# A change to a kernel

A Trainium2 kernel in raw Bass. Each change is traced through the code before it is run; then its result is given, and at the end why.

## The inputs

From the reference program:

~~~python
D_MODEL = 1024
BATCH = 1
SEQ = 512
DEPTH = 1
HEAD_DIM = 64
N_DIFF_HEADS = 4
DIFF_V_DIM = 2 * HEAD_DIM
N_SB_HEADS = 8
DIFF_QK_WIDTH = N_DIFF_HEADS * 2 * HEAD_DIM
DIFF_V_WIDTH = N_DIFF_HEADS * DIFF_V_DIM
SB_WIDTH = N_SB_HEADS * HEAD_DIM
MIX_WIDTH = DIFF_V_WIDTH + SB_WIDTH
QKV_WIDTH = 2 * DIFF_QK_WIDTH + DIFF_V_WIDTH + 3 * SB_WIDTH
QKV_SPLITS = (DIFF_QK_WIDTH, 2 * DIFF_QK_WIDTH, 2 * DIFF_QK_WIDTH + DIFF_V_WIDTH,
              2 * DIFF_QK_WIDTH + DIFF_V_WIDTH + SB_WIDTH,
              2 * DIFF_QK_WIDTH + DIFF_V_WIDTH + 2 * SB_WIDTH)
D_FF = 2816
CONV_WIDTH = 3
N_BUCKETS = 32
MAX_DISTANCE = 128
Q_BLOCK = 128
RMS_EPS = 1e-6
GRID_W = 64
CTX_LEN = 256
N_Q_HEADS = 8
N_KV_HEADS = 2
GROUP = N_Q_HEADS // N_KV_HEADS
WINDOW = 128
BLOCK = 128
ROPE_THETA = 10000.0
N_FOURIER_GROUPS = 4
FOURIER_GROUP_CH = 128
FOURIER_W = N_FOURIER_GROUPS * FOURIER_GROUP_CH
Q_W = N_Q_HEADS * HEAD_DIM
KV_W = N_KV_HEADS * HEAD_DIM
EPS = 1e-6
NEG = -1e30
def setup_inputs(seed=0):
    out = dict(first_inputs(seed))
    for name, value in second_inputs(seed + 1).items():
        if name != "x":
            out[name + "_2"] = value
    return out
def setup_inputs(seed=0):
    import zlib
    import numpy as np
    out = dict(_drawn_inputs(seed))
    spreads = {}
    factors = {'lambda_q1': 3.856,
     'lambda_k1': 2.799,
     'lambda_q2': 23.482,
     'conv_b': 6.78,
     'ctx_2': 3.563,
     'b_mod_2': 6.204,
     'g_pre1_2': 6.377,
     'g_post1_2': 6.934,
     'g_pre2_2': 4.413,
     'g_post2_2': 6.575,
     'sink_2': 8.0,
     'conv_b_2': 42.199}
    for name, (base, spread) in spreads.items():
        noise = np.random.default_rng([zlib.crc32(name.encode()), seed]).standard_normal(out[name].shape)
        drawn = base * np.exp(spread * noise) if base else spread * noise
        out[name] = __import__('jax').numpy.asarray(drawn.astype(out[name].dtype))
    for name, factor in factors.items():
        out[name] = (out[name] * factor).astype(out[name].dtype)
    return out
~~~

## The kernel

This version passes the check below. Parts that the changes do not touch are left out, as marked.

~~~python
import math
import numpy as np
import concourse.bass as bass
from concourse import mybir
T = 512
D = 1024
NF = 22
EPS = 1e-6
LAM_INIT = 0.2
NEG = -1e30
ZCAP = 320.0
SBNEG = -1e5
# ... lines 13 to 24 left out
_CC = [("ident", 128), ("ones", 128), ("tri", 128), ("blk", 128), ("sbmask", 512), ("mlow", 128), ("mhigh", 128),
# ... lines 26 to 32 left out
NS = 5
# ... lines 34 to 36 left out
_STREAM = [("w_oa", 4), ("w_ob", 4), ("w_up", 44), ("w_down", 22), ("w_k2", 1), ("w_q2", 3), ("w_v2", 1), ("w_q3", 1), ("w_f2", 4), ("w_g2", 16), ("w_dft", 2),
           ("w_p", 8), ("w_out2", 8), ("w_up2", 44), ("w_down2", 22)]
CH = {n: i for i, n in enumerate(_FIRST)}
_at = len(_FIRST)
for _n, _w in _STREAM:
    CH[_n] = _at
    _at += _w
NCHUNK = _at
def build(nc, a, out):
# ... lines 46 to 49 left out
    for name, size in [("H", 32768), ("A", 49152), ("M", 32768), ("X", 16384), ("W", 40960), ("P", 12288),
# ... lines 51 to 58 left out
    X = at("X", "X", 0, [128, 8, T])
    raw = [at(f"raw{i}", "W", 8192 * i, [128, 1024]) for i in range(NS)]
    wlo = [at(f"wlo{i}", "W", 8192 * i, [128, 1024], f32r) for i in range(NS)]
    whi = [at(f"whi{i}", "W", 8192 * i + 4096, [128, 1024], f32r) for i in range(NS)]
# ... lines 63 to 67 left out
    ones = at("ones", "K", kk + 512, [128, 128])
# ... lines 69 to 86 left out
    G1, G1c, P1, G2, P2 = (small[:, 120 + 8 * i:128 + 8 * i] for i in range(5))
# ... lines 88 to 92 left out
    G_a, G_b, G_c, G_d, G_r, G_s = (at(n, "G", 2048 * i, [128, T])
                                    for i, n in enumerate(("G_a", "G_b", "G_c", "G_d", "G_r", "G_s")))
# ... lines 95 to 103 left out
    QK = {f"{n}{j}": at(f"{n}_{j}", "A", 16384 + 4096 * i + 2048 * j, [128, T])
          for i, n in enumerate(("sq", "sk", "dq", "dk")) for j in range(2)}
# ... lines 106 to 117 left out
    L0 = at("L0", "X", 0, [128, 2, 512])
    L1 = at("L1", "X", 4096, [128, 2, 384])
    L2 = at("L2", "X", 7168, [128, 2, 256])
    L3 = [at(f"L3{i}", "X", 9216 + 1024 * i, [128, 2, 128]) for i in range(2)]
# ... lines 122 to 124 left out
    llo = [at("L0lo", "X", 0, [128, 2, 512], f32r), at("L1lo", "X", 4096, [128, 2, 384], f32r),
           at("L2lo", "X", 7168, [128, 2, 256], f32r),
           [at(f"L3{i}lo", "X", 9216 + 1024 * i, [128, 2, 128], f32r) for i in range(2)]]
    trir = at("trir", "G", 11264, [128, 128], f32r)
    restr = at("restr", "G", 11776, [128, 128], f32r)
    sbr = at("sbr", "X", 11264, [128, T])
    sbt = at("sbt", "X", 13312, [128, T])
    Y_A = at("Y_A", "A", 0, [128, 8, T])
# ... lines 133 to 145 left out
    N_PE = 6
    v_pe = [sq_m[8 + c][:, 0:256] for c in range(N_PE)]
    sq_p = [G_s, G_b, G_a, G_c, G_d, sq_m[0], sq_m[1], sq_m[2]]
    sq_s = [at(f"sq_s{i}", "A", 32768 + 2048 * i, [128, T]) for i in range(8)]
    sq_a = [G_c, G_d, sq_m[0], sq_m[1], sq_m[4], sq_m[5], sq_m[6], sq_m[7]]
    sq_b = [G_c, G_d, *sq_m[8:14]]
# ... lines 152 to 182 left out
    PS = nc.alloc_psum_tensor("PS", [128, 8, T], f32).ap()
# ... lines 184 to 188 left out
    RS = {n: i + 1 for i, n in enumerate(("x", "p0a", "p0b", "s", "ctx", "p1a", "n0a", "p1b", "n0b", "p2a", "p2b", "n1a", "n1b",
                                          "p3a", "p3b"))}
    STAT = {n: i + 1 for i, n in enumerate(("x", "p0a", "p0b", "s", "p1a", "p1b", "p2a", "p2b", "p3a", "p3b"))}
    HALF = {"a": slice(0, 256), "b": slice(256, 512)}
    FULL = slice(0, T)
    SQ_BANK = {(0, "a"): 6, (0, "b"): 4, (1, "a"): 6, (1, "b"): 6}
# ... lines 195 to 197 left out
    PA = {0: 0, 1: 9, 2: 23, 3: 32}
    XN = {0: 0, 1: 16, 2: 32, 3: 48}
# ... lines 200 to 223 left out
    def load_to(e, state, n):
        while state[0] < min(n, NCHUNK):
            i = state[0]
            if i >= NS:
                e.wait_ge(q["w_done"], i - NS + 1)
            if CH["w_oa"] <= i < CH["w_up"]:
                dst, src = raw[i % NS].rearrange("p (o c) -> p o c", o=2), source_o(i)
                e.dma_start(dst[:, :, 0:384], src[0]).then_inc(q[f"raw_o{i % NS}"], 16)
                e.dma_start(dst[:, :, 384:512], src[1]).then_inc(q[f"raw{i % NS}"], 16)
                state[0] += 1
                continue
            if i < 4:
                e.dma_start(raw[i][:, 512:1024], source(i)[:, 512:1024]).then_inc(q[f"raw{i}"], 16)
                state[0] += 1
                continue
            e.dma_start(raw[i % NS], source(i)).then_inc(q[f"raw{i % NS}"], 16)
            state[0] += 1
    def hi_to(e, state, n):
        while state[0] < min(n, NCHUNK):
# ... lines 243 to 248 left out
            e.wait_ge(q[f"raw{i % NS}"], 16 * (i // NS + 1))
            if CH["w_oa"] <= i < CH["w_up"]:
                e.wait_ge(q[f"raw_o{i % NS}"], 16 * ((i - CH["w_oa"]) // NS + 1 + (i % NS < 4)))
            if i - CH["w_dft"] in (0, 1):
                e.activation(parity_first(whi[i % NS]), parity_apart(raw[i % NS]), ACT.Copy).then_inc(q["w_hi"], 1)
            else:
                e.activation(whi[i % NS], raw[i % NS], ACT.Copy).then_inc(q["w_hi"], 1)
            state[0] += 1
    def lo_to(e, state, n):
        while state[0] < min(n, NCHUNK):
# ... lines 259 to 265 left out
            if i - CH["w_dft"] in (0, 1):
                e.tensor_tensor(parity_first(dftlo[i - CH["w_dft"]]), parity_apart(raw[i % NS]),
                                parity_first(whi[i % NS]).bitcast(f32), ALU.subtract).then_inc(q["w_lo"], 1)
            else:
                e.tensor_tensor(wlo[i % NS], raw[i % NS], whi[i % NS].bitcast(f32), ALU.subtract).then_inc(q["w_lo"], 1)
# ... lines 271 to 282 left out
    def wtile(i, k):
        return whi[i % NS][:, 128 * k:128 * k + 128], wlo[i % NS][:, 128 * k:128 * k + 128]
    def whalf(i, j):
        return whi[i % NS][:, 512 * j:512 * j + 512], wlo[i % NS][:, 512 * j:512 * j + 512]
# ... lines 287 to 290 left out
    def products(e, o, lhs, rhs, first, last, own=False):
# ... lines 292 to 379 left out
    def sync_program(e):
        ld = [0]
        def const(name, dst, lo, hi):
            e.dma_start(dst, a["consts"][:, lo:hi]).then_inc(q["l_ones" if name == "ones" else "l_masks"], 16)
# ... lines 384 to 387 left out
        for i in range(1, 4):
            e.dma_start(X[:, 2 * i:2 * i + 2, :], a["x"][:, 2 * i:2 * i + 2, :]).then_inc(q[f"l_x{i}"], 16)
            load_to(e, ld, i)
        load_to(e, ld, 4)
        e.dma_start(vec[:, ng:NV], a["vec"][:, ng:NV]).then_inc(q["l_vec"], 16)
        const("ones", ones, *CCOL["ones"])
        e.dma_start(onehot, a["onehot"]).then_inc(q["l_onehot"], 16)
        load_to(e, ld, 5)
        const("ident", ident, *CCOL["ident"])
        const("tri", tri, *CCOL["tri"])
        const("blk", blk, *CCOL["blk"])
        const("sbmask", sbmask, *CCOL["sbmask"])
        mod_load(e, 0)
        mod_load(e, 1)
        load_to(e, ld, 4 + NS)
        e.wait_ge(q["brow"], 5)
        e.dma_start(a["scratch"], brow).then_inc(q["l_brow"], 16)
        mod_load(e, 2)
        mod_load(e, 3)
        e.wait_ge(q["l_brow"], 16)
        win = bass.AP(tensor=a["scratch"].tensor, offset=127, ap=[[4 * 640 - 1, 128], [640, 4], [1, 512]])
        e.dma_start(BW, win).then_inc(q["l_brow"], 16)
        for t in range(len(HALVES)):
            load_to(e, ld, LEFT[t] + NS)
            for n in range(4, 16):
                if T_MOD_AT[n - 2] == t:
                    mod_load(e, n)
        load_to(e, ld, CH["w_oa"] + 1 + NS)
        e.wait_ge(q["sb_tri"], 16)
        e.wait_ge(q["mix"], HN["sb", 3] + 1)
        e.dma_start(X, a["x"]).then_inc(q["l_xback"], 16)
        load_to(e, ld, CH["w_up"] + NS)
        e.wait_ge(q["w_done"], CH["w_up"])
        e.dma_start(Xc, a["ctx"]).then_inc(q["l_xback"], 16)
        mod_load(e, 16)
        mod_load(e, 17)
        load_to(e, ld, CH["w_down"] + NS)
        for n in range(18, 40):
            load_to(e, ld, CH["w_down"] + D_MOD_AT[n - 2] + NS)
            mod_load(e, n)
        load_to(e, ld, CH["w_q3"])
        e.wait_ge(q["kvc_mm"], 2)
        e.dma_start(bmf, a["consts"][:, CCOL["mlow"][0]:CCOL["mhigh"][1]].rearrange("p (a b) -> p a b", a=2)
                    ).then_inc(q["l_c2"], 16)
        e.dma_start(ccs, a["consts"][:, CCOL["cc"][0]:CCOL["sc"][1]]).then_inc(q["l_c2"], 16)
        e.wait_ge(q["n_lo"], 16)
        e.dma_start(ropeC, a["rope"][:, 0, :]).then_inc(q["l_rope"], 16)
        e.dma_start(ropeS, a["rope"][:, 1, :]).then_inc(q["l_rope"], 16)
        load_to(e, ld, CH["w_p"] + NS)
        e.wait_ge(q["w_done"], CH["w_p"])
        mod_load(e, 40)
        mod_load(e, 41)
        for o, ns in enumerate(((42, 43), (44,), (45, 46), (47,))):
# ... lines 441 to 456 stand in the diff
        def acc_columns(g, bank, at):
            e.wait_ge(q["mod_acc"], MOD_OPS[4 * g + 4])
            for n in range(4):
                for v in range(mod_vectors(g)):
                    last = e.matmul(PS[:, bank, at + 2 * n + v:at + 2 * n + v + 128], mod_sum(g, v)[:, 128 * n:128 * n + 128],
                                    ones, start=True, stop=True)
            last.then_inc(q["mcol"], 1)
        e.wait_ge(q["warm"], 1)
        for _ in range(5):
            e.matmul(PS[:, 7, 0:384], G_r[:, 0:128], G_r[:, 0:384], start=True, stop=True)
        for k in range(0, 4, 2):
            for j in range(4):
                if k == 0:
                    e.wait_ge(q["w_lo_first"], j + 1)
                for i in range(k, k + 2):
                    if j == 0:
                        e.wait_ge(q["h_lo"], i + 1)
                    products(e, PS[:, j, :], wtile(j, i), hx(i), i == 0, False)
        for j in range(4):
            if j == 3:
                e.wait_ge(q["l_ones"], 16)
                e.wait_ge(q["x_acc"], 7)
                e.matmul(PS[:, 7, :], ones, G_s, start=True, stop=True).then_inc(q["stat"], 1)
                e.wait_ge(q["setup"], 4)
                e.matmul(PS[:, 6, 0:2], ones, lprod, start=True, stop=True).then_inc(q["lam_mm"], 1)
            e.wait_ge(q["w_lo"], j + 1)
            for k in range(4, 8):
                if j == 0:
                    e.wait_ge(q["h_lo"], k + 1)
                last = products(e, PS[:, j, :], wtile(j, k), hx(k), False, k == 7)
            last.then_inc(q["w_done"], 1)
        def bias_part(j, o, lo, hi):
            e.matmul(o, tblhi[:, j, :], onehotr[:, lo:hi], start=True, stop=False)
            return e.matmul(o, tbllo[:, j, :], onehotr[:, lo:hi], start=False, stop=True)
        def bias_row(j):
            bias_part(j, PS[:, 4 + j % 2, :], 0, 512).then_inc(q["brow_mm"], 1)
        e.wait_ge(q["setup_act"], 2)
        e.wait_ge(q["tbl_hi"], 2)
        e.wait_ge(q["tbl_lo"], 1)
        for j in range(4):
            last = bias_part(j, PS[:, 6, 128 * j:128 * j + 128], 512, 640)
        last.then_inc(q["brow_mm"], 1)
        bias_row(0)
        bias_row(1)
        e.wait_ge(q["l_masks"], 64)
        e.wait_ge(q["r"], RS["x"])
# ... lines 503 to 530 left out
        def sb_scores(s):
# ... lines 532 to 535 left out
            for h in range(2):
                p = slice(64 * h, 64 * h + 64)
                last = e.matmul(PS[:, h, 0:w], QK[f"sk{j % 2}"][p, 128 * kb:128 * kb + 128],
                                QK[f"sq{j % 2}"][p, 128 * kb:T], start=True, stop=True)
# ... lines 540 to 630 left out
        for t in range(16 + LAG + 4):
# ... lines 632 to 654 left out
            if t == 14:
                e.wait_ge(q["head_q"], HV["d", 1] + 1)
                e.wait_ge(*unit_out(19))
                e.matmul(PS[:, 7, :], ones, dnr, start=True, stop=True).then_inc(q["head_st"], 1)
            elif t % 4 == 2 and t >= 10:
                head_stat(("d", (t - 10) // 4), ones, dnr)
# ... lines 661 to 676 left out
        def post_stat(count, bank, cols):
            e.wait_ge(q["p_acc"], count)
            e.matmul(PS[:, bank, cols], ones, G_s[:, cols], start=True, stop=True).then_inc(q["stat"], 1)
# ... lines 680 to 699 left out
        e.wait_ge(q["r_ln"], RS["p0a"])
# ... lines 701 to 717 left out
        def ctx_sum(c):
            e.wait_ge(q["ctx_sq"], c + 1)
            e.matmul(PS[:, 7, 0:256], ones, G_abcd[2 + c % 2][:, 0:256], start=c == 0,
                     stop=c == 7).then_inc(q["ctx_mm"], 1)
        for n in range(4, 2 * NF):
# ... lines 723 to 727 left out
            if n == 4:
                e.wait_ge(q["s_acc"], 7)
                e.wait_ge(q["head_ln"], 8)
                e.matmul(PS[:, 6, :], ones, sq_s[0], start=True, stop=True).then_inc(q["stat"], 1)
# ... lines 732 to 742 left out
                last = products(e, PS[:, bank, cols], wtile(i, k), hcx(k), k == 0, k == 7)
            last.then_inc(q["kvc_mm"], 1)
        def down(layer, i0, bank_free):
            for f in range(NF - 2):
                e.wait_ge(q["dd_lo"], NF * layer + f + 1)
                e.wait_ge(q["w_lo"], i0 + f + 1)
                for o in (6, 7, 2, 3, 4, 5, 0, 1):
                    if f == 0:
                        e.wait_ge(*bank_free[o])
                    last = products(e, PS[:, o, :], wtile(i0 + f, o), (Dhi[f % 4], Dlo[f % 4]), f == 0, False)
                last.then_inc(q["w_done"], 1)
            post = 2 * layer + 1
            for h in "ab":
                for i, o in enumerate(DN_ORDER):
                    if h == "b":
                        e.wait_ge(q["p_y"], PY[post] + i + 1)
                    for f in (NF - 2, NF - 1):
                        if h == "a" and i == 0:
                            e.wait_ge(q["dd_lo"], NF * layer + f + 1)
                            e.wait_ge(q["w_lo"], i0 + f + 1)
                        last = products(e, PS[:, o, HALF[h]], wtile(i0 + f, o),
                                        (Dhi[f % 4][:, HALF[h]], Dlo[f % 4][:, HALF[h]]), False, f == NF - 1, h == "b")
                        if h == "b" and i == 7:
                            last.then_inc(q["w_done"], 1)
                    if h == "a" or i < 7:
                        last.then_inc(q["dn_o"], 1)
                    if h == "b" and i == 1:
                        e.wait_ge(q["p_yb"], layer + 1)
                        if layer == 0:
                            context_product(CH["w_k2"], 6, HALF["b"])
                        post_stat(PA[post] + 7, 6, HALF["a"])
        e.wait_ge(q["r_ln"], RS["s"])
        down(0, CH["w_down"], [(q["up_u"], 43), (q["up_u"], 44), (q["up_u"], 39), (q["up_u"], 40), (q["up_u"], 41),
                               (q["up_u"], 42), (q["r_ln"], RS["s"]), (q["r_ln"], RS["ctx"])])
        def squares_sum(layer, h, c, sq):
            e.wait_ge(q["sq_a"], 16 * layer + nth(h) + c + 1)
            e.matmul(PS[:, SQ_BANK[layer, h], HALF[h]], ones, sq[c][:, HALF[h]], start=c == 0, stop=c == 7).then_inc(q["sq_mm"], 1)
        def group_half_a(layer, cs, sq):
            for k in range(8):
                e.wait_ge(q["n_lo"], 16 * layer + k + 1)
                for j, c in enumerate(cs):
                    if k == 0:
                        e.wait_ge(q["w_lo"], c + 1)
                    products(e, PS[:, j, HALF["a"]], wtile(c, k), (Hhi[:, k, HALF["a"]], Hlo[:, k, HALF["a"]]), k == 0,
                             k == 7)
                if k == 5:
                    e.wait_ge(q["r_ln"], RS[f"p{layer + 1}b"])
                if layer == 0 and k in (5, 6):
                    squares_sum(layer, "b", 2 * k - 10, sq)
                    squares_sum(layer, "b", 2 * k - 9, sq)
                if layer == 1 and k == 5:
                    for c in range(8):
                        squares_sum(layer, "b", c, sq)
            if layer == 0:
                for c in range(4, 8):
                    squares_sum(layer, "b", c, sq)
        def group_half_b(layer, cs):
            for k in range(5):
                e.wait_ge(q["n_lo"], 16 * layer + 8 + k + 1)
                for j, c in enumerate(cs):
                    products(e, PS[:, j, HALF["b"]], wtile(c, k), (Hhi[:, k, HALF["b"]], Hlo[:, k, HALF["b"]]), k == 0,
                             False)
            for j, c in enumerate(cs):
                for k in range(5, 8):
                    if j == 0:
                        e.wait_ge(q["n_lo"], 16 * layer + 8 + k + 1)
                    last = products(e, PS[:, j, HALF["b"]], wtile(c, k), (Hhi[:, k, HALF["b"]], Hlo[:, k, HALF["b"]]),
                                    False, k == 7)
                last.then_inc(q["w_done"], 1)
        cK, cV = CH["w_k2"], CH["w_v2"]
        e.wait_ge(q["p_y"], PY[1] + 9)
        acc_columns(4, 7, 0)
        acc_columns(5, 7, 8)
        e.wait_ge(q["r_ln"], RS["p1a"])
        for c in range(8):
            squares_sum(0, "a", c, sq_a)
        for g in range(6, 10):
            acc_columns(g, 7, 8 * (g - 4))
        cs = [cK, CH["w_q2"], CH["w_q2"] + 1, CH["w_q2"] + 2]
        e.wait_ge(q["r_ln"], RS["n0a"])
        e.wait_ge(q["p_y"], PY[1] + 15)
        post_stat(PA[1] + 14, 4, HALF["b"])
        group_half_a(0, cs, sq_a)
        context_product(cV, 5, HALF["a"])
        group_half_b(0, cs)
        def v_turn():
            e.wait_ge(q["v2_ev"], 1)
            for i in range(4):
                last = e.transpose(PS[:, 4, 128 * i:128 * i + 128], VT[:, 128 * i:128 * i + 128], ident)
            last.then_inc(q["v2_mm"], 1)
            for i in range(2):
                last = e.transpose(PS[:, 0, 128 * i:128 * i + 128], VCt[:, 128 * i:128 * i + 128], ident)
            last.then_inc(q["v2_mm"], 1)
        e.wait_ge(q["kvc_ev"], 2)
        chunk_product(e, cV, hx, 4)
        e.wait_ge(q["r_ln"], RS["n0b"])
        chunk_product(e, CH["w_q3"], hx, 6)
        half = [0]
        def fill():
            n, i = half[0] // 2, half[0] % 2
            if i == 0:
                if n == 0:
# ... lines 845 to 927 left out
        for g in range(4):
# ... lines 929 to 932 left out
            for r in range(2):
                for i in range(4):
# ... lines 935 to 938 left out
                    w = (parity_first(whi[(CH["w_dft"] + trig) % NS])[:, s, r, :], parity_first(dftlo[trig])[:, s, r, :])
# ... lines 940 to 965 left out
                e.wait_ge(q["g_ev"], 16)
            elif o % 2 == 0:
                e.wait_ge(q["mg_ab"], 10 + o)
            e.wait_ge(q["w_lo"], CH["w_out2"] + o + 1)
            for k in range(8):
                if o == 0:
                    e.wait_ge(q["mg_lo"], k + 1)
                last = products(e, PS[:, OUT_BANK[o], :], wtile(CH["w_out2"] + o, k), (MGhi[:, k, :], MGlo[:, k, :]),
                                k == 0, k == 7)
            last.then_inc(q["w_done"], 1)
        e.wait_ge(q["mg_ab"], 16)
        for h in "ab":
            for o in (6, 7):
                if h == "a":
                    e.wait_ge(q["w_lo"], CH["w_out2"] + o + 1)
                else:
                    e.wait_ge(q["p_y"], PY[2] + o + 1)
                for k in range(8):
                    last = products(e, PS[:, OUT_BANK[o], HALF[h]], wtile(CH["w_out2"] + o, k),
                                    (MGhi[:, k, HALF[h]], MGlo[:, k, HALF[h]]), k == 0, k == 7)
                    if h == "b" and o == 6 and k == 3:
                        e.wait_ge(q["p_y"], PY[2] + 2)
                        post_stat(PA[2] + 7, 7, HALF["a"])
                last.then_inc(q["out2_mm" if h == "a" else "w_done"], 1)
        for c in range(8):
            squares_sum(1, "a", c, sq_b)
            if c == 4:
                post_stat(PA[2] + 9, 7, HALF["b"])
        acc_columns(10, 5, 0)
        acc_columns(11, 5, 8)
        e.wait_ge(q["p_y"], PY[3])
        e.wait_ge(q["r_ln"], RS["n1a"])
        group_half_a(1, range(CH["w_up2"], CH["w_up2"] + 4), sq_b)
        group_half_b(1, range(CH["w_up2"], CH["w_up2"] + 4))
        def up2_free(n):
            return (q["up2_act"], n // 2 + 1) if n % 2 else (q["up2_c"], n + 2)
        for n in range(4, 2 * NF):
            if n >= 6:
                e.wait_ge(*up2_free(n - 6))
            if n == 5:
                e.wait_ge(q["mod"], 6)
            chunk_product(e, CH["w_up2"] + n, hx, n % 6)
        down(1, CH["w_down2"], [up2_free(42), up2_free(43), up2_free(38), up2_free(39), up2_free(40), up2_free(41),
# ... lines 1009 to 1024 stand in the diff
        def split_to(n):
            hi_to(e, hs, n)
        def act(o, i, func, sem, **kw):
            return e.activation(o, i, func, **kw).then_inc(q[sem], 1)
        for c in range(2):
            e.dma_start(X[:, c, :], a["x"][:, c, :]).then_inc(q[f"l_x0{c}"], 16)
        ln_exp(e)
        def scaled_x(c):
            e.wait_ge(q[f"l_x0{c}" if c < 2 else f"l_x{c // 2}"], 16)
            act(Hhi[:, c, :], X[:, c, :], ACT.Identity, "h_hi", scale=vc("g_pre1", c))
        def first_hi(i):
            e.wait_ge(q[f"raw_o{i}"], 16)
            act(whi[i][:, 0:512], raw[i][:, 0:512], ACT.Copy, "w_hi_first")
        first_hi(0)
        e.wait_ge(q["l_gain"], 16)
        scaled_x(0)
        scaled_x(1)
        for i in range(1, 4):
            first_hi(i)
        for c in range(8):
            if c >= 5:
                e.wait_ge(q["x_acc"], c - 4)
            if c < 6:
                scaled_x(c + 2)
                if c in (1, 3, 5):
                    split_to(c // 2 + 1)
            act(G_abcd[c % 4] if c else G_s, X[:, c, :], ACT.Square, "x_sq")
        split_to(5)
        e.wait_ge(q["l_vec"], 16)
        act(csil, vc("c", n=16), ACT.Silu, "setup_act")
        ln_exp(e)
        e.wait_ge(q["tbl"], 4)
        act(tblhi, tbl, ACT.Copy, "tbl_hi")
        e.wait_ge(q["l_onehot"], 16)
        act(onehotr, onehot, ACT.Copy, "tbl_hi")
        e.wait_ge(q["lam_mm"], 1)
        act(lexp, PS[:, 6, 0:2], ACT.Exp, "setup_act")
        split_to(6)
        def rstd(dst, bank, cols, stat, n, norm):
            e.wait_ge(stat, n)
            act(dst, PS[:, bank, cols], ACT.Ln, "r_ln", bias=epsc, scale=1.0 / D)
            e.wait_ge(q["r_ln"], RS[norm])
            act(dst, dst, ACT.Exp, "r", scale=-0.5)
# ... lines 1068 to 1140 left out
        for t in range(16 + LAG + 5):
# ... lines 1142 to 1157 left out
            if t < len(HALVES):
                split_to((LEFT[t - 1] if t else 4) + NS)
# ... lines 1160 to 1182 left out
            if t < len(HALVES):
                split_to(LEFT_0[t] + NS)
        def post_chunk(layer, i, o, bank, cols, acc, sq=None):
            if acc:
                e.wait_ge(q["p_acc"], PA[layer] + acc)
            act((sq or (G_abcd[i % 2] if i else G_s))[:, cols], PS[:, bank, cols], ACT.Square, "p_sq")
            act((Y_M if layer == 2 else Y_A)[:, o, cols], PS[:, bank, cols], ACT.Copy, "p_y")
        def post_rstd(norm, bank, cols):
            rstd(G_r[:, cols], bank, cols, q["stat"], STAT[norm], norm)
        first_heads(7)
        for n, (o, h) in enumerate(O_LAST):
# ... lines 1194 to 1199 left out
            if o >= 3:
                e.wait_ge(q["p_acc"], o - 2)
            act((G_abcd[o % 2] if o else G_s)[:, cols], Y_A[:, o, cols], ACT.Square, "p_sq")
            if (o, h) == (6, "b"):
                post_rstd("p0a", 7, HALF["a"])
        def scaled(h, c):
            e.wait_ge(q["x_new"], nth(h) + c + 1)
            act(Hhi[:, c, HALF[h]], X[:, c, HALF[h]], ACT.Identity, "h_hi", scale=vc("g_pre2", c))
            act(sq_s[c][:, HALF[h]], X[:, c, HALF[h]], ACT.Square, "s_sq")
# ... lines 1209 to 1216 left out
        rstd(G_s, 6, FULL, q["stat"], STAT["s"], "s")
# ... lines 1218 to 1226 left out
        def ctx_step(i):
# ... lines 1228 to 1233 left out
            elif i == 9:
                ln_exp(e)
                rstd(G_r[:, 0:256], 7, HALF["a"], q["ctx_mm"], 8, "ctx")
# ... lines 1237 to 1266 left out
        def down(layer, i0):
# ... lines 1268 to 1275 left out
            for h in "ab":
                for i, o in enumerate(DN_ORDER):
                    if h == "a" and i == 0:
                        e.wait_ge(q["dd_lo"], NF * layer + 8)
                    if h == "b" and i == 0:
                        e.wait_ge(q["p_yb"], layer + 1)
                        act(sq_p[0][:, HALF[h]], Y_A[:, o, HALF[h]], ACT.Square, "p_sq")
# ... lines 1283 to 1290 left out
                    else:
                        post_chunk(post, i, o, o, HALF[h], 0, sq_p[i])
        down(0, CH["w_down"])
        def squared(layer, h, c, sq):
            e.wait_ge(q["x_new"], XN[layer + 1] + nth(h) + c + 1)
            act(sq[c][:, HALF[h]], X[:, c, HALF[h]], ACT.Square, "sq_a")
        def norm_rstd(layer, h):
            rstd(G_r[:, HALF[h]], SQ_BANK[layer, h], HALF[h], q["sq_mm"], 16 * layer + nth(h) + 8, f"n{layer}{h}")
        def normed(layer, h, c, shift):
            e.wait_ge(q["n_v"], 16 * layer + nth(h) + c + 1)
            if c == 0:
                e.wait_ge(q["w_done"], CH["w_k2"] if layer == 0 else CH["w_up2"])
            act(Hhi[:, c, HALF[h]], n_v[layer][c % 3][:, HALF[h]], ACT.Identity, "n_hi", bias=shift)
        for c in range(8):
            squared(0, "a", c, sq_a)
# ... lines 1306 to 1312 left out
        for c in range(8):
            squared(0, "b", c, sq_a)
# ... lines 1315 to 1424 left out
        split_to(CH["w_up2"] + 3)
# ... lines 1426 to 1431 left out
        squared(1, "a", 0, sq_b)
        squared(1, "a", 1, sq_b)
        e.wait_ge(q["w_done"], CH["w_out2"] + 8)
        post_chunk(2, 7, 7, OUT_BANK[7], HALF["b"], 7 - 2)
        for c in range(2, 8):
            if c == 6:
                post_rstd("p2b", 7, HALF["b"])
            squared(1, "a", c, sq_b)
            if c == 4:
                split_to(CH["w_up2"] + 4)
# ... lines 1442 to 1444 left out
        for c in range(8):
            squared(1, "b", c, sq_b)
# ... lines 1447 to 1453 left out
        split_to(CH["w_up2"] + 4 + AHEAD - 1)
        for n in range(2 * NF):
            f = n // 2
            if n >= 4:
                split_to(CH["w_up2"] + n + AHEAD)
            if n in (2 * NF - 5, 2 * NF - 3):
                prep_hi(1, CH["w_down2"], (n - 2 * NF + 5) // 2)
            if n % 2 == 0:
                e.wait_ge(q["w_done"], CH["w_up2"] + n + 1)
# ... lines 1463 to 1470 left out
        for c in range(N_PE):
            e.wait_ge(q["x_pe"], c + 1)
            act(X[:, c, HALF["b"]], PS[:, c, HALF["b"]], ACT.Copy, "x_out")
    def vector_program(e):
# ... lines 1475 to 1481 left out
        def stt(o, x, s1, y, op0, op1, sem):
            return e.scalar_tensor_tensor(o, x, s1, y, op0, op1).then_inc(q[sem], 1)
# ... lines 1484 to 1488 left out
        for c in range(8):
# ... lines 1490 to 1493 left out
            stt(Hlo[:, c, :], X[:, c, :], vc("g_pre1", c), Hhi[:, c, :].bitcast(f32), ALU.mult, ALU.subtract, "h_lo")
# ... lines 1495 to 1505 left out
        for h in range(4):
            ts(tbl[:, h, :], ones[0:33, :], vec[0:33, COL["table"][0] + h:COL["table"][0] + h + 1], 1.0, ALU.mult,
# ... lines 1508 to 1514 left out
        ts(lamc, lamc, LAM_INIT, 1.0, ALU.add, ALU.mult, "setup")
# ... lines 1516 to 1527 left out
        tt(restr, ones, tri, ALU.subtract, "rest")
        e.wait_ge(q["r"], RS["x"])
# ... lines 1530 to 1534 left out
        def sb_logits(s):
# ... lines 1536 to 1541 left out
            stt(Z[s % 2][:, :, 0:w], PS[:, 0:2, 0:w], ZCAP, sbmask[:, None, 0:w].to_broadcast([128, 2, w]), ALU.min,
                ALU.add, "sb_z")
# ... lines 1544 to 1548 left out
        def sb_exponents(s):
# ... lines 1550 to 1552 left out
            stt(z, z, 0.125, PS[:, 2:4, 128 * kb:T], ALU.mult, ALU.subtract, "sb_a")
        def d_logits(s):
# ... lines 1555 to 1561 left out
            stt(l[:, :, 0:n], PS[:, 0:2, 0:n], 0.125, BW[:, h:h + 1, 512 - n:512].to_broadcast([128, 2, n]),
                ALU.mult, ALU.add, "d_l")
            e.wait_ge(q["d_l"], s + 1)
            e.tensor_reduce(dmx[:, s % 4, :], l[:, :, 0:n], AX.X, ALU.max, negate=True).then_inc(q["d_mx"], 1)
        def d_weights(s):
# ... lines 1567 to 1575 left out
            stt(l[:, 0, 0:n], l[:, 0, 0:n], drs[:, g, 0:1], l[:, 1, 0:n], ALU.mult, ALU.subtract, "d_w")
        def head_norm(head, r, v, gain):
            e.wait_ge(q["head_r"], HN[head] + 1)
            stt(v, v, gain, r, ALU.mult, ALU.mult, "head_n")
# ... lines 1580 to 1584 left out
        def mod_part(count):
            for _ in range(count):
# ... lines 1587 to 1594 left out
                if k:
                    e.wait_ge(q["mod_acc"], MOD_OPS[n] + i - nv + 1)
                    stt(o, x, c, o, ALU.mult, ALU.add, "mod_acc")
# ... lines 1598 to 1603 left out
        def mod_add(g, bank, at):
            v = mod_vectors(g)
            e.wait_ge(q["mcol"], g + 1)
            tt(MOD[:, 4 * g:4 * g + 4, 0:v], PS[:, bank, at:at + 8].rearrange("p (j e) -> p j e", e=2)[:, :, 0:v],
               vc("bmod", 4 * g, n=4).unsqueeze(2).to_broadcast([128, 4, v]), ALU.add, "mod")
        def mod_adds(g, h, bank):
            e.wait_ge(q["mcol"], h)
            tt(MOD[:, 4 * g:4 * h, 0], PS[:, bank, 0:8 * (h - g)].rearrange("p (j e) -> p j e", e=2)[:, :, 0],
               vc("bmod", 4 * g, n=4 * (h - g)), ALU.add, "mod")
        for t in range(16 + LAG + 5):
# ... lines 1614 to 1638 left out
            if t < len(HALVES):
                split_to((LEFT[t - 1] if t else 4) + NS)
# ... lines 1641 to 1659 left out
            if t < len(HALVES):
                split_to(LEFT_0[t] + NS)
        def post_sum(layer, n, m, i, cols, sq=None):
            e.wait_ge(q["p_sq"], SQ[layer] + n + 1)
            if m > 1:
                e.wait_ge(q["p_acc"], PA[layer] + m - 1)
            tt(G_s[:, cols], G_s[:, cols], (sq or G_abcd[i % 2])[:, cols], ALU.add, "p_acc")
        def residual(layer, h, c, gains, at=None):
            cols, n = HALF[h] if h else FULL, XN[layer] + nth(h) + c if at is None else at
            v = G_abcd[c % 2][:, cols]
            if c == 0:
                e.wait_ge(q["r"], RS[f"p{layer}{h}"])
            if c >= 2:
                e.wait_ge(q["x_new"], n - 1)
            tt(v, (Y_M if layer == 2 else Y_A)[:, c, cols], G_r[:, cols], ALU.mult, "p_v")
            e.wait_ge(q["p_v"], n + 1)
            stt(X[:, c, cols], v, gains[:, c:c + 1], X[:, c, cols], ALU.mult, ALU.add, "x_new")
        for n, (o, h) in enumerate(O_LAST):
# ... lines 1678 to 1684 left out
            tt(Y_A[:, o, cols], PS[:, o % 5, cols], PART_O[:, o, cols], ALU.add, "p_y")
# ... lines 1686 to 1689 left out
        def scaled_lo(h, c):
            e.wait_ge(q["h_hi"], 8 + nth(h) + c + 1)
            stt(Hlo[:, c, HALF[h]], X[:, c, HALF[h]], vc("g_pre2", c), Hhi[:, c, HALF[h]].bitcast(f32), ALU.mult, ALU.subtract,
                "h_lo")
        e.wait_ge(q["l_xback"], 16)
        for h in "ab":
            for c in range(8):
                residual(0, h, c, vc("g_post1", n=8))
# ... lines 1698 to 1707 left out
        for c in range(1, 8):
# ... lines 1709 to 1712 left out
            tt(sq_s[0], sq_s[0], sq_s[c], ALU.add, "s_acc")
        e.wait_ge(q["mod"], 4)
        stt(G1, MOD[:, 8:16, 0], 1.0, vc("h_pre1", n=8), ALU.add, ALU.mult, "gains")
        stt(G1c, MOD[:, 8:16, 1], 1.0, vc("h_pre1", n=8), ALU.add, ALU.mult, "gains")
# ... lines 1717 to 1720 left out
        def up1_second(n):
# ... lines 1722 to 1725 left out
            stt(dst[:, 2:T], u[:, 0:T - 2], vc("cw", col), dst[:, 2:T], ALU.mult, ALU.add, "up_c")
            e.wait_ge(q["up_c"], 2 * n + 1)
            stt(dst[:, 1:T], u[:, 0:T - 1], vc("cw", 44 + col), dst[:, 1:T], ALU.mult, ALU.add, "up_c")
# ... lines 1729 to 1732 left out
        e.wait_ge(q["r"], RS["s"])
        for n in range(2 * NF):
# ... lines 1735 to 1743 left out
            tt(G_abcd[n % 2], PS[:, n % 6, :], G_s, ALU.mult, "up_u")
# ... lines 1745 to 1747 left out
        def down(layer, i0):
# ... lines 1749 to 1756 left out
            def first_b():
                o = DN_ORDER[0]
                e.wait_ge(q["dn_o"], 15 * layer + 9)
                ts(Y_A[:, o, HALF["b"]], PS[:, o, HALF["b"]], 1.0, 1.0, ALU.mult, ALU.mult, "p_yb")
# ... lines 1761 to 1766 left out
        def down_sums_b(layer, i0, i1):
            for i in range(i0, i1):
                post_sum(2 * layer + 1, 8 + i, 7 + i, i, HALF["b"], sq_p[i])
        down(0, CH["w_down"])
        def normed(layer, h, gains, shift):
            cols, n = HALF[h], 16 * layer + nth(h)
            e.wait_ge(q["r"], RS[f"n{layer}{h}"])
            for c in range(10):
                if c < 8:
                    if c >= 3:
                        e.wait_ge(q["n_lo"], n + c - 2)
                    elif c == 0:
                        e.wait_ge(q["x_new"], XN[layer + 1] + nth(h) + 8)
                        e.wait_ge(q["gains"], 2 if layer == 0 else 4)
                    stt(n_v[layer][c % 3][:, cols], X[:, c, cols], gains[:, c:c + 1], G_r[:, cols], ALU.mult, ALU.mult, "n_v")
                if c > 1:
                    e.wait_ge(q["n_hi"], n + c - 1)
                    stt(Hlo[:, c - 2, cols], n_v[layer][(c - 2) % 3][:, cols], shift(c - 2), Hhi[:, c - 2, cols].bitcast(f32),
                        ALU.add, ALU.subtract, "n_lo")
        down_sums_b(0, 1, 3)
        for c in range(8):
            residual(1, "a", c, vc("g_post2", n=8))
        down_sums_b(0, 3, 8)
        split_to(CH["w_v2"])
        normed(0, "a", G1, lambda c: MOD[:, c, 0:1])
        for c in range(8):
            residual(1, "b", c, vc("g_post2", n=8))
# ... lines 1794 to 1799 left out
        def rope(i, x):
# ... lines 1801 to 1810 left out
            tt(x, x, G_b, ALU.add, "rp")
# ... lines 1812 to 1817 left out
        stt(G2, MOD[:, 32:40, 0], 1.0, vc("h_pre2", n=8), ALU.add, ALU.mult, "gains")
# ... lines 1819 to 1823 left out
        def fold(n):
            e.wait_ge(q["f_t"], n + 1)
            tt(Fs[:, n, 0:256], PS[:, 7, 0:256], Ft[:, n, 256:512], ALU.add, "f_fold")
# ... lines 1827 to 1838 left out
        def a_stats(p):
# ... lines 1840 to 1845 left out
            e.tensor_reduce(amx[:, i, :], flat[:, :, 0:n], AX.X, ALU.max, negate=True).then_inc(q["a_st"], 1)
# ... lines 1847 to 1849 left out
            stt(anm[:, i, :], amx[:, i, :], 0.125, nsk, ALU.mult, ALU.min, "a_st")
            e.wait_ge(q["a_st"], 5 * p + 2)
            tt(ask[:, i, :], anm[:, i, :], sink, ALU.add, "a_st")
        def a_scaled(p):
            n, i = 128 * (a_geom(p)[3] + 2), p % 2
            e.wait_ge(q["a_e"], 3 * p + 3)
            tt(atot[:, i, :], asum[:, i, :], ask[:, i, :], ALU.add, "a_st")
# ... lines 1857 to 1897 left out
        for o in range(8):
# ... lines 1899 to 1916 left out
            tt(u, u, v, ALU.add, "mg_v")
            e.wait_ge(q["mg_hi"], o + 1)
            tt(MGlo[:, o, :], u, MGhi[:, o, :].bitcast(f32), ALU.subtract, "mg_lo")
        for o in range(6):
            mod_part((4, 3, 3, 2, 2, 2)[o])
            split_to(CH["w_out2"] + o + AHEAD)
            if o:
                post_sum(2, o, o, o, FULL)
        split_to(CH["w_up2"] + 3)
        for o in (6, 7):
            post_sum(2, o, o, o, HALF["a"])
        for c in range(8):
            residual(2, "a", c, P1)
            if c == 4:
                for o in (6, 7):
                    post_sum(2, 2 + o, 2 + o, o, HALF["b"])
        split_to(CH["w_up2"] + 4)
        residual(2, "b", 0, P1)
        normed(1, "a", G2, lambda c: MOD[:, 24 + c, 0:1])
        for c in range(1, 8):
            residual(2, "b", c, P1)
        normed(1, "b", G2, lambda c: MOD[:, 24 + c, 0:1])
        mod_adds(10, 12, 5)
        e.wait_ge(q["mod"], 6)
        tt(P2, MOD[:, 40:48, 0], vc("h_post2", n=8), ALU.mult, "gains")
        def up2_second(n):
            f = n // 2
            src, dst = PS[:, n % 6, :], C[f % 4]
            if n % 2 == 0:
                e.wait_ge(q["up2_m"], f + 1)
                stt(dst[:, 1:T], src[:, 0:T - 1], vc("dw", f), dst[:, 1:T], ALU.mult, ALU.add, "up2_c")
                e.wait_ge(q["up2_c"], n + 1)
                stt(dst[:, 0:T - 1], src[:, 1:T], vc("dw", 2 * NF + f), dst[:, 0:T - 1], ALU.mult, ALU.add, "up2_c")
            else:
                e.wait_ge(q["up2_s"], f + 1)
                e.wait_ge(q["w_done"], CH["w_up2"] + n + 1)
                tt(ACTV[:, f, :], src, dst, ALU.mult, "up2_act")
        split_to(CH["w_up2"] + 4 + AHEAD - 1)
        for n in range(2 * NF):
            if n >= 4:
                split_to(CH["w_up2"] + n + AHEAD)
            if n in (2 * NF - 5, 2 * NF - 3):
                prep_lo(1, (n - 2 * NF + 5) // 2)
            if n:
                up2_second(n - 1)
# ... lines 1962 to 1974 stand in the diff
            e.wait_ge(q["x_sq"], c + 1)
            if c > 1:
                e.wait_ge(q["x_acc"], c - 1)
            e.tensor_tensor(G_s, G_s, G_abcd[c % 4], ALU.add).then_inc(q["x_acc"], 1)
        for c in range(8):
            v = G_abcd[2 + c % 2][:, 0:256]
            if c == 0:
                e.wait_ge(q["r"], RS["ctx"])
            if c >= 2:
                e.wait_ge(q["hc_lo"], c - 1)
            e.tensor_tensor(v, Xc[:, c, :], G_r[:, 0:256], ALU.mult).then_inc(q["ctx_v"], 1)
            if c:
                e.wait_ge(q["hc_hi"], c)
                w = G_abcd[2 + (c - 1) % 2][:, 0:256]
                e.tensor_tensor(HClo[:, c - 1, :], w, HChi[:, c - 1, :].bitcast(f32),
                                ALU.subtract).then_inc(q["hc_lo"], 1)
# ... lines 1991 to 1996 stand in the diff
            sync_program(e)
        @block.scalar
        def _(e):
            scalar_program(e)
        @block.vector
        def _(e):
            vector_program(e)
        @block.gpsimd
        def _(e):
            gpsimd_program(e)
        @block.tensor
        def _(e):
            tensor_program(e)
def _shapes_only():
    i = np.arange(128)
    k, q = i[:, None], i[None, :]
    c = np.zeros((128, NC), np.float32)
    def put(name, v):
        c[:, CCOL[name][0]:CCOL[name][1]] = v
    put("ident", np.eye(128))
    put("ones", 1.0)
    put("tri", k >= q)
    put("blk", (k // 64) == (q // 64))
    m = np.zeros((128, 512))
    m[:, :128] = np.where(k < q, 0.0, SBNEG)
    put("sbmask", m)
    put("mlow", np.where(q >= k, 0.0, NEG))
    put("mhigh", np.where(q <= k, 0.0, NEG))
    d = i % 32
    src = np.where(d < 16, i + 16, i - 16)
    put("perm", (i[:, None] == src[None, :]))
    cc = np.outer(i, i) % 128 * (2 * np.pi / 128)
    norm = 1.0 / math.sqrt(512 * 128)
    put("cc", np.cos(cc))
    put("sc", -np.sin(cc))
    rel = 511 - np.arange(640)
    n = np.maximum(rel, 0)
    nf = np.maximum(n, 1).astype(np.float32)
    large = 16 + (np.log(nf / np.float32(16)) / np.float32(math.log(8)) * np.float32(16)).astype(np.int32)
    bucket = np.where(n < 16, n, np.minimum(large, 31))
    onehot = np.zeros((33, 640), np.float32)
    onehot[bucket, np.arange(640)] = 1.0
    onehot[:, rel < 0] = 0.0
# ... lines 2040 to 2053 left out
def kernel(**inputs):
# ... lines 2055 to 2099 left out
    arrays = {
# ... lines 2101 to 2110 left out
        "w_out2": by_out(x["w_out_2"][0]), "w_up2": up2[alt], "w_down2": x["w_down_2"][0].reshape(22, 128, 1024),
# ... lines 2112 to 2124 left out
~~~

## The check

Each version is built for the chip and then run in the instruction-level simulator with its race detector on. The run must end, and the outputs must be finite and agree with the reference within bounds. A version can fail by a data race, a semaphore race, a deadlock, NaN or inf, wrong values, a read of memory that it has not written, or a refusal by the build. The simulator fills memory that was never written with NaN and refuses most reads of bytes that still belong to an earlier tile.

## Change 1, to the kernel above

~~~diff
--- before.py
+++ after.py
@@ -441,16 +441,17 @@
             load_to(e, ld, CH["w_out2"] + o + NS)
             for n in ns:
                 mod_load(e, n)
+        load_to(e, ld, CH["w_up2"] + 12 + NS)
+        e.wait_ge(q["x_new"], XN[3])
+        e.dma_start(out[:, :, HALF["a"]], X[:, :, HALF["a"]]).then_inc(q["l_res"], 16)
         load_to(e, ld, NCHUNK)
-        for c in range(0, 8, 2):
-            e.wait_ge(q["x_new"], XN[3] + c + 2)
-            e.dma_start(out[:, c:c + 2, HALF["a"]], X[:, c:c + 2, HALF["a"]]).then_inc(q["l_out"], 16)
         for c in (0, 2, 6, 4):
             if c < N_PE:
                 e.wait_ge(q["x_out"], c + 2)
             else:
-                e.wait_ge(q["x_new"], XN[3] + 8 + c - N_PE + 2)
+                e.wait_ge(q["x_new"], XN[3] + c - N_PE + 2)
             e.dma_start(out[:, c:c + 2, HALF["b"]], X[:, c:c + 2, HALF["b"]]).then_inc(q["l_out"], 16)
+        e.wait_ge(q["l_res"], 16)
         e.wait_ge(q["l_out"], 128)
         e.nop().then_inc(q["end"], 1)
     def tensor_program(e):
@@ -1009,16 +1010,18 @@
                                 (q["r_ln"], RS["n1b"]), (q["r_ln"], RS["p2b"])])
         e.wait_ge(q["r_ln"], RS["p3a"])
         e.wait_ge(q["p_yb"], 2)
-        for i in range(8):
+        e.wait_ge(q["p_acc"], PA[3] + 7 + 5)
+        e.matmul(PS[:, 6, HALF["b"]], ones, G_s[:, HALF["b"]], start=True, stop=False)
+        for i in (6, 7):
             e.wait_ge(q["p_sq"], SQ[3] + 8 + i + 1)
-            last = e.matmul(PS[:, 6, HALF["b"]], ones, sq_p[i][:, HALF["b"]], start=i == 0, stop=i == 7)
+            last = e.matmul(PS[:, 6, HALF["b"]], ones, sq_p[i][:, HALF["b"]], start=False, stop=i == 7)
         last.then_inc(q["stat"], 1)
         e.wait_ge(q["x_new"], XN[3])
         e.wait_ge(q["p_y"], PY[3] + 15)
         for c in range(N_PE):
             e.matmul(PS[:, c, HALF["b"]], ident, X[:, c, HALF["b"]], start=True, stop=False)
         for c in range(N_PE):
-            e.wait_ge(q["p_w"], c + 1)
+            e.wait_ge(q["p_w"], 8 + c + 1)
             e.matmul(PS[:, c, HALF["b"]], ident, v_pe[c], start=False, stop=True).then_inc(q["x_pe"], 1)
     def scalar_program(e):
         hs = [0]
@@ -1962,13 +1965,22 @@
         up2_second(2 * NF - 1)
         down(1, CH["w_down2"])
         e.wait_ge(q["gains"], 5)
-        for c in range(8):
-            residual(3, "a", c, P2)
+        def update_a(c):
+            y = Y_A[:, c, HALF["a"]]
+            stt(y, y, P2[:, c:c + 1], G_r[:, HALF["a"]], ALU.mult, ALU.mult, "p_w")
+        e.wait_ge(q["r"], RS["p3a"])
+        update_a(0)
+        for c in range(1, 3):
+            down_sums_b(1, c, c + 1)
+            update_a(c)
+        down_sums_b(1, 3, 6)
+        for c in range(3, 8):
+            update_a(c)
         e.wait_ge(q["r"], RS["p3b"])
         for c in range(N_PE):
             stt(v_pe[c], Y_A[:, c, HALF["b"]], P2[:, c:c + 1], G_r[:, HALF["b"]], ALU.mult, ALU.mult, "p_w")
         for c in range(N_PE, 8):
-            residual(3, "b", c, P2, XN[3] + 8 + c - N_PE)
+            residual(3, "b", c, P2, XN[3] + c - N_PE)
     def gpsimd_program(e):
         e.memset(G_r, 0.0).then_inc(q["warm"], 1)
         for c in range(1, 8):
@@ -1991,6 +2003,10 @@
         e.wait_ge(q["hc_hi"], 8)
         e.tensor_tensor(HClo[:, 7, :], G_abcd[3][:, 0:256], HChi[:, 7, :].bitcast(f32),
                         ALU.subtract).then_inc(q["hc_lo"], 1)
+        e.wait_ge(q["l_res"], 16)
+        for c in range(0, 8, 2):
+            e.wait_ge(q["p_w"], c + 2)
+            e.dma_start(out[:, c:c + 2, HALF["a"]], Y_A[:, c:c + 2, HALF["a"]], accum_op=ALU.add).then_inc(q["l_out"], 16)
     with nc.Block() as block:
         @block.sync
         def _(e):
~~~

### Trace

Step 1. The diff in order.
- Sync: a new `load_to(e, ld, CH["w_up2"] + 12 + NS)`, a wait for `x_new` at `XN[3]`, and one store of `X` half a into `out` on `l_res`. The four half-a stores go. The `x_new` count for chunks 6 and 7 drops by 8, and a wait on `l_res` is added.
- Tensor: the last statistic in bank 6 columns 256:512 takes `G_s` half b plus `sq_p[6]` and `sq_p[7]`. The `p_w` waits rise by 8.
- Vector: `residual(3, "a", ...)` becomes `update_a`, in place in `Y_A`, on `p_w`. `down_sums_b(1, ...)` is added for i = 1 to 5. The half-b residual numbers drop by 8.
- GpSimd: four accumulating stores from `Y_A` half a into `out`, on `l_out`.

Step 2. Can the sync queue block at the new wait while PE needs weights? The last chunk loaded before it is index `w_up2 + 16`, which needs `w_done >= w_up2 + 12`. PE reaches that only after `group_half_b(1, ...)`, whose `n_lo` waits need `normed(1, "b", ...)`. On the Vector queue that follows `residual(2, "b", 7)`. `XN[3]` = 48 and layers 0, 1 and 2 give 16 increments each, so `x_new` is already 48. The queue goes on to `load_to(e, ld, NCHUNK)`, and no cycle forms.

Step 3. Does the bulk store read settled data? At 48 every layer-2 residual is complete. Later writers of `X` are `residual(3, "b", c)` for c = 6, 7 and `act(X[:, c, HALF["b"]], ...)`, both in columns 256:512. The removed residual was the only later writer of columns 0:256. The store may stay in flight without meeting a write.

Step 4. GpSimd order. An accumulate reads its destination and writes it back later, so the plain store must have landed. The Trainium skill, in its page on DMA bandwidth and descriptors, says only the full increment of 16 means the data is there. `e.wait_ge(q["l_res"], 16)` is that full count, with one DMA on the semaphore. The four accumulates cover chunks 0:2, 2:4, 4:6 and 6:8 of half a, so they share no byte. The half-b stores use other columns. None of these pairs needs an order.

Step 5. Is the operation legal? The same skill page ties accumulation to the GpSimd queue, and that is the issuer. Source and destination are [128, 2, 256] with 256 adjacent elements per run; `Y_A` is created with the same default type as `X`, which was stored to `out` uncast. Each transfer has 256 runs, which is small. The build's allocation for descriptor scratch lies in unseen lines. The declaration of `q`, and thus how `l_res` arises, is also left out.

Step 6. `p_w` counts. `update_a` for c = 0 to 7 gives 1 to 8; the `v_pe` loop gives 9 to 14. GpSimd waits for 2, 4, 6, 8, matching chunks (0,1) to (6,7), since the updates are issued in ascending c. PE waits for `8 + c + 1`, 9 for c = 0 and 14 for c = 5. Only the Vector engine increments it.

Step 7. Is `Y_A` half a ready, and safe to overwrite? It is written by ScalarE in `post_chunk`, before the `Exp` that brings `r` to `RS["p3a"]` = 14; that statistic needs all eight half-a squares, and the last copy precedes the `Exp` on the same strict FIFO. `e.wait_ge(q["r"], RS["p3a"])` stands before `update_a(0)`. The squares read PSUM, except `sq_p[0]`, which reads half b of `Y_A`. So no other reader of half a remains in the printed code. Input and output of the `stt` coincide exactly, and each chunk is touched once. `P2` is covered by the `gains` wait at 5, and `G_r` half a is not rewritten, since p3b goes to the other columns.

Step 8. The sums. `post_sum(3, 8 + i, 7 + i, i, HALF["b"], sq_p[i])` with i = 1 waits `p_sq >= SQ[3] + 10` and `p_acc >= 32 + 7` = 39. Seven half-a sums give 39, the count that `post_stat(PA[post] + 7, ...)` uses. i = 3 waits for 41 and i = 5 for 43, ending at 44. PE waits for `PA[3] + 7 + 5` = 44. At that point `G_s` half b holds squares 0 to 5, because `sq_p[0]` is `G_s`. Squares 6 and 7 come in by matmul, so all eight chunks are counted once.
The square for i = 0 is earlier on ScalarE than the one counted by `SQ[3] + 10`, so its write to `G_s` is complete. The interleaved `update_a` calls touch neither `G_s` nor `G_b`.

Step 9. PSUM bank 6. `r_ln >= RS["p3a"]` shows that half a of the statistic was read, and `p_yb >= 2` that the Vector read of the held chunk was done; both waits remain. The first matmul has `start=True`, the next two `start=False`, and nothing else opens bank 6 between them. `last.then_inc(q["stat"], 1)` still gives one increment, taking `stat` to `STAT["p3b"]` = 10.

Step 10. Does the new Vector work close a cycle? Vector waits for `r` p3a, which needs the PE statistic issued in `down` after i = 1 of half b; it does not depend on the new sums. Vector then waits for half-b squares up to i = 5; ScalarE's `post_chunk` there has `acc` 0 and takes no `p_acc` wait. PE waits for 44 after `down`. The dependencies run ScalarE to Vector to PE to ScalarE for p3b, without a return. Lines 1463 to 1470 of the scalar queue are not shown.

Step 11. Half-b residuals. For c = 6 the number is 48: wait `x_new >= 47`, `p_v` rises from 48 to 49, and the wait is for 49. For c = 7 it is 49: waits for 48 and 50. Sync waits for `48 + 6 - 6 + 2` = 50, both chunks. Reuse of `G_a`: its last reader as `sq_p[2]` is a Vector sum before 44, and `r` at p3b lies after it. The same chain covers `G_b`. These counts would have hung or gone stale had one stayed at the old base; all moved together.

Step 12. `l_out`: four increments of 16 from GpSimd and four from sync make 128. The final wait needs all eight, so no subset can meet it.

Step 13. Weighing. No printed line yields a certain or possible fault. The riskiest access is the read-modify-write of `out` half a after the plain store, closed by `e.wait_ge(q["l_res"], 16)` on the GpSimd queue. What remains is the unseen declaration of `q` and the build's acceptance of the accumulating DMA. The forecast is that the version will pass.

Verdict before the run: it passes the check (chance of passing: 84 in 100).

### Result

The version failed with a semaphore race.

~~~text
SemaphoreRace: SP (I-776) increments semaphore 134:l_out from 64 to 80 and is not ordered after Pool (I-13075)'s wait for it >= 64, which can be met by Pool (I-5652) (incremented it to 16), Pool (I-5654) (incremented it to 32), Pool (I-5656) (incremented it to 48), Pool (I-5658) (incremented it to 64) and also by Pool (I-5654) (incremented it to 32), Pool (I-5656) (incremented it to 48), Pool (I-5658) (incremented it to 64) and this update: on hardware the wait may pass after either.
~~~

## Trying a fix

The message concerns `l_out`. Pool I-5652 to I-5658, the accumulating stores that the change put on `q["l_out"]`, bring it to 64; an SP half-b store takes it from 64 to 80. Pool I-13075 waits for 64. No printed line of `gpsimd_program` has that wait; it is likely one that the build adds for Pool's own 4 * 16. Half-b stores wait for `x_out` or `x_new`, never for Pool's stores, so one SP store and three Pool stores can also make 64. Step 12 checked only the total of 128. Pool's stores must alone feed the awaited count, and the build has no semaphore left for another name. The half-b stores can count on `l_res`, provided that they follow its first 16, which Pool also awaits. The existing SP wait moves before them.

~~~diff
--- before.py
+++ after.py
@@ -446,4 +446,5 @@
         e.dma_start(out[:, :, HALF["a"]], X[:, :, HALF["a"]]).then_inc(q["l_res"], 16)
         load_to(e, ld, NCHUNK)
+        e.wait_ge(q["l_res"], 16)
         for c in (0, 2, 6, 4):
             if c < N_PE:
@@ -451,7 +452,7 @@
             else:
                 e.wait_ge(q["x_new"], XN[3] + c - N_PE + 2)
-            e.dma_start(out[:, c:c + 2, HALF["b"]], X[:, c:c + 2, HALF["b"]]).then_inc(q["l_out"], 16)
-        e.wait_ge(q["l_res"], 16)
-        e.wait_ge(q["l_out"], 128)
+            e.dma_start(out[:, c:c + 2, HALF["b"]], X[:, c:c + 2, HALF["b"]]).then_inc(q["l_res"], 16)
+        e.wait_ge(q["l_res"], 80)
+        e.wait_ge(q["l_out"], 64)
         e.nop().then_inc(q["end"], 1)
     def tensor_program(e):
~~~

`l_out` now has only Pool's 64, so no SP increment can meet Pool's wait. On `l_res`, the bulk store gives 16 and the half-b stores 64, hence 80 at the end. Those later increments follow SP's wait for 16, so they are ordered after the increment that Pool's wait counted. No semaphore is added, and the bulk store needs nothing issued after that wait, so no cycle forms. A data race hidden by this message is the remaining risk. Chance of passing: 88 in 100.

The patched version passed the check.

The run confirms that with Pool alone on `l_out` the race is gone; the patched version was not run on a chip. The patch cures the fault and keeps the change, but half-b stores no longer overlap the plain store. "The build has no semaphore left for another name" rests on no printed line. That the builder adds Pool's wait stays a guess. No run tested moving the `l_res` wait alone.

## Why change 1 failed

An increment that a wait for at least a count did not count, and that can stand in for a counted one, passes only when ordered after that wait or after the increments counted; sync's had neither order. Before the change sync issued all eight stores and awaited all 128. The Trainium skill's DMA page warns that transfers sharing a semaphore can pass a wait before one has landed. Harm is unclear, since sync still waited for 128.

The trace in hindsight. Step 12 went wrong: "The final wait needs all eight, so no subset can meet it." That holds for sync's printed `e.wait_ge(q["l_out"], 128)`. It was assumed to be the only wait on `l_out`, and a total was allowed to stand in for ownership of the semaphore.

The printed code showed the weakness. GpSimd's `.then_inc(q["l_out"], 16)` and sync's half-b `.then_inc(q["l_out"], 16)` had no order between them, so a partial count did not say whose stores had landed. The plain store had `l_res`, but the Pool stores had no semaphore apart from sync's.

Step 13 then ranked the read-modify-write of `out` as the riskiest access and left the mixed semaphore out. Its "No printed line yields a certain or possible fault" was too strong, since both unordered increments were printed. The counts of steps 6, 8 and 11 hold. The patched version passed with them unchanged, so the run showed no second fault.

To carry over. When a change moves some DMAs to another issuing queue, check that each queue's completions go to a semaphore that the other queue does not raise. A final wait for the full total does not protect a wait for one queue's share.
